# A change to a kernel

A Trainium2 kernel in Tile for eight cores. Each change is traced through the code before it is run; then its result is given, and at the end why.

## The inputs

From the reference program:

~~~python
D_MODEL = 1024
BATCH = 1
SEQ = 512
DEPTH = 2
N_A = DEPTH // 2
N_B = DEPTH - N_A
PLE_DIM = 256
SSM_WIDTH = D_MODEL
SSM_GROUP = 16
SSM_GROUPS = SSM_WIDTH // SSM_GROUP
SSM_STATE = 64
SSM_CHUNK = 128
DT_MIN = 0.001
DT_MAX = 0.1
HEAD_DIM = 64
V_DIM = 2 * HEAD_DIM
N_HEADS = D_MODEL // V_DIM
ATTN_WIDTH = N_HEADS * V_DIM
Q_BLOCK = 128
REL_BUCKETS = 32
REL_MAX_EXACT = REL_BUCKETS // 2
REL_MAX_DIST = 128
EPS = 1e-6
NEG_INF = -1e30
kernel_name = "yoco_s5_diffattn_hybrid"
_drawn_inputs = setup_float32
def setup_float32(seed: int = 0) -> dict:
    key = jax.random.key(0)
    ks = iter(jax.random.split(key, 40))
    def nrm(shape, std):
        return jax.random.normal(next(ks), shape, jnp.float32) * std
    def gain(shape):
        return 1.0 + nrm(shape, 0.02)
    E, G, P, C = SSM_WIDTH, SSM_GROUPS, SSM_STATE, SSM_GROUP
    inp = {}
    inp['x'] = nrm((BATCH, SEQ, D_MODEL), 1.0)
    inp['p'] = nrm((DEPTH, BATCH, SEQ, PLE_DIM), 1.0)
    inp['a_norm_g'] = gain((N_A, D_MODEL))
    inp['a_w_in'] = nrm((N_A, D_MODEL, 2 * E), D_MODEL ** -0.5)
    inp['a_lam_re'] = -0.5 + nrm((N_A, G, P), 0.01)
    inp['a_lam_im'] = jnp.float32(math.pi) * jnp.arange(P, dtype=jnp.float32) + nrm((N_A, G, P), 0.01)
    inp['a_log_dt'] = jax.random.uniform(next(ks), (N_A, G), jnp.float32, math.log(DT_MIN), math.log(DT_MAX))
    inp['a_b_re'] = nrm((N_A, G, P, C), (2 * C) ** -0.5)
    inp['a_b_im'] = nrm((N_A, G, P, C), (2 * C) ** -0.5)
    inp['a_c_re'] = nrm((N_A, G, C, P), 0.5)
    inp['a_c_im'] = nrm((N_A, G, C, P), 0.5)
    inp['a_d'] = nrm((N_A, E), 1.0)
    inp['a_w_glu'] = nrm((N_A, E, 2 * E), E ** -0.5)
    inp['a_w_out'] = nrm((N_A, E, D_MODEL), E ** -0.5)
    inp['kv_norm_g'] = gain((D_MODEL,))
    inp['w_k'] = nrm((D_MODEL, N_HEADS * 2 * HEAD_DIM), D_MODEL ** -0.5)
    inp['w_v'] = nrm((D_MODEL, N_HEADS * V_DIM), D_MODEL ** -0.5)
    inp['k_norm_g'] = gain((HEAD_DIM,))
    inp['b_norm_g'] = gain((N_B, D_MODEL))
    inp['b_w_in'] = nrm((N_B, D_MODEL, N_HEADS * 2 * HEAD_DIM + ATTN_WIDTH), D_MODEL ** -0.5)
    inp['b_q_norm_g'] = gain((N_B, HEAD_DIM))
    inp['b_lam_q1'] = nrm((N_B, HEAD_DIM), 0.1)
    inp['b_lam_k1'] = nrm((N_B, HEAD_DIM), 0.1)
    inp['b_lam_q2'] = nrm((N_B, HEAD_DIM), 0.1)
    inp['b_lam_k2'] = nrm((N_B, HEAD_DIM), 0.1)
    inp['b_subln_g'] = gain((N_B, V_DIM))
    inp['b_w_out'] = nrm((N_B, ATTN_WIDTH, D_MODEL), ATTN_WIDTH ** -0.5)
    inp['rel_bias'] = nrm((REL_BUCKETS, N_HEADS), 0.5)
    inp['ple_w_proj'] = nrm((DEPTH, PLE_DIM, D_MODEL), 0.5 * PLE_DIM ** -0.5)
    inp['ple_w_gate'] = nrm((DEPTH, D_MODEL, D_MODEL), D_MODEL ** -0.5)
    return inp
def setup_float32(seed=0):
    import zlib
    import numpy as np
    out = dict(_drawn_inputs(seed))
    spreads = {}
    factors = {'a_norm_g': 7.872,
     'a_lam_re': 8.0,
     'kv_norm_g': 5.733,
     'k_norm_g': 8.0,
     'b_norm_g': 5.893,
     'b_q_norm_g': 8.0,
     'b_lam_q1': 5.462,
     'b_lam_k1': 8.0,
     'b_subln_g': 8.0}
    for name, (base, spread) in spreads.items():
        noise = np.random.default_rng([zlib.crc32(name.encode()), seed]).standard_normal(out[name].shape)
        drawn = base * np.exp(spread * noise) if base else spread * noise
        out[name] = __import__('jax').numpy.asarray(drawn.astype(out[name].dtype))
    for name, factor in factors.items():
        out[name] = (out[name] * factor).astype(out[name].dtype)
    return out
def setup_inputs():
    return {k: jnp.asarray(v).astype(jnp.bfloat16) for k, v in setup_float32(0).items()}
~~~

## The kernel

This version passes the check below.

~~~python
import math
import ml_dtypes
import numpy as np
import concourse.bass as bass
import concourse.tile as tile
from concourse import mybir
F32 = mybir.dt.float32
F16 = mybir.dt.float16
BF = mybir.dt.bfloat16
A = mybir.AluOpType
AF = mybir.ActivationFunctionType
AX = mybir.AxisListType
GROUPS = [list(range(8))]
EPS = 1e-6
LAM_INIT = 0.8 - 0.6 * math.exp(-0.3)
TWO_PI = 6.283185
def input_shard_spec():
    s = ("core_a", "core_b", "hbm")
    return {
        "x": (None, s, None),
        "p": (None, None, s, None),
        "a_lam_re": (None, s, None),
        "a_lam_im": (None, s, None),
        "a_log_dt": (None, s),
        "a_b_re": (None, s, None, None),
        "a_b_im": (None, s, None, None),
        "a_c_re": (None, s, None, None),
        "a_c_im": (None, s, None, None),
        "a_d": (None, s),
        "w_k": (None, s),
        "w_v": (None, s),
        "rel_bias": (None, s),
    }
def _bucket(rel):
    n = max(rel, 0)
    if n < 16:
        return n
    nf = np.float32(n)
    v = np.log(nf / np.float32(16)) / np.float32(math.log(128 / 16)) * np.float32(16)
    return min(16 + int(np.float32(v)), 31)
def _consts():
    c = np.zeros((128, 73), np.float32)
    c[:, 0:9] = np.arange(9)[None]
    c[:, 9:73] = np.arange(1, 65)[None]
    oh = np.zeros((33, 640), np.float32)
    for x in range(640):
        rel = 511 - x
        if rel >= 0:
            oh[_bucket(rel), x] = 1
        else:
            oh[32, x] = 1
    sel = np.zeros((2, 8, 4, 128), np.float32)
    for t in range(4):
        for c_ in range(2):
            sel[:, 2 * t + c_, t, 64 * c_ : 64 * c_ + 64] = 1
    return c, oh, sel.reshape(16, 512)
def kernel(tc, ins, outs):
    nc = tc.nc
    out = outs[0]
    V, S, G, PE, SP = nc.vector, nc.scalar, nc.gpsimd, nc.tensor, nc.sync
    cst_np, oh_np, sel_np = _consts()
    cst_d = nc.inline_tensor(cst_np, name="cst")
    oh_d = nc.inline_tensor(oh_np.astype(ml_dtypes.bfloat16), name="onehot")
    sel_d = nc.inline_tensor(sel_np.astype(ml_dtypes.bfloat16), name="sel")
    id_d = nc.inline_tensor(np.eye(128).astype(ml_dtypes.bfloat16), name="ident")
    from contextlib import ExitStack
    with ExitStack() as es:
        sb = es.enter_context(tc.sbuf_pool(name="sb", bufs=1))
        rot = es.enter_context(tc.sbuf_pool(name="rot", bufs=2))
        ps = es.enter_context(tc.psum_pool(name="ps", bufs=4))
        psS = es.enter_context(tc.psum_pool(name="psS", bufs=1))
        dr = es.enter_context(tc.tile_pool(name="dr", bufs=1, space=bass.MemoryType.DRAM))
        es.enter_context(nc.allow_non_contiguous_dma(reason="small parameter layouts"))
        es.enter_context(nc.allow_low_precision(reason="fp16 activations"))
        def bank(name, shape=None, dt=F32):
            return ps.tile(shape or [128, 512], dt, name=name, tag="b")
        ET = mybir.EngineType
        es.enter_context(
            tc.manual_schedule(engines={ET.Activation, ET.SP, ET.PE, ET.DVE, ET.Pool})
        )
        I32 = mybir.dt.int32
        AG = dict(repeat="R p f -> S p R f")
        A2A = dict(rearrange="R p S f -> S p R f")
        def open_(dsts, stream):
            cm = tc.collective(replica_groups=GROUPS, shared_outs=dsts, sems=len(dsts), stream=stream)
            return cm, cm.__enter__(), dsts
        def send_(opened, srcs, between=None, **kw):
            cm, cc, dsts = opened
            incs = []
            for d, s_, rs in zip(dsts, srcs, cc.sems):
                if incs and between:
                    between()
                incs.append(cc.remote_dma_broadcast_einops(d, s_, remote_sem=rs, **kw))
            for d, rs, inc in zip(dsts, cc.sems, incs):
                cc.wait_inc(rs, inc, acquire=[d])
            cm.__exit__(None, None, None)
        xt0 = sb.tile([128, 2, 8, 4, 64], F16, name="xt0")
        yallt = sb.tile([128, 2, 8, 256], F16, name="yallt")
        yall = [yallt[:, h] for h in range(2)]
        y2a = sb.tile([128, 8, 64], F16, name="y2a")
        xallt = sb.tile([128, 2, 8, 4, 64], F16, name="xallt")
        xall = [xallt[:, h] for h in range(2)]
        stall = sb.tile([128, 8, 2, 64], F16, name="stall")
        o2a = sb.tile([128, 8, 64], F16, name="o2a")
        V1 = sb.tile([16, 128], BF, name="V1")
        ldt = sb.tile([4, 2], BF, name="ldt")
        cst = sb.tile([128, 73], F32, name="cst")
        bt = sb.tile([128, 2, 4, 16], BF, name="bt")
        ct_n = sb.tile([128, 2, 64], BF, name="ct_n")
        xo = sb.tile([64, 1024], BF, name="xo")
        idb = sb.tile([128, 128], BF, name="idb")
        SP.dma_start(out=xo[:], in_=ins["x"][0])
        S.dma_start(out=idb[:], in_=id_d[:, :])
        SP.dma_start(out=V1[0:4, :], in_=ins["a_lam_re"][0].rearrange("(q g) p -> q (g p)", g=2))
        SP.dma_start(out=V1[4:8, :], in_=ins["a_lam_im"][0].rearrange("(q g) p -> q (g p)", g=2))
        S.dma_start(out=V1[8:16, :], in_=ins["a_norm_g"][0].rearrange("(k p) -> k p", p=128))
        G.dma_start(out=ldt[:], in_=ins["a_log_dt"][0, :].rearrange("(q g) -> q g", g=2))
        G.dma_start(out=cst[:], in_=cst_d[:, :])
        c0 = open_([xt0[:, h].rearrange("p r k t -> p r (k t)") for h in range(2)], "c0")
        pid = SP.partition_id()
        wuz = sb.tile([128, 8, 2, 128], BF, name="wuz", tag="wa")
        win = ins["a_w_in"][0].rearrange("(k p) n -> p k n", p=128)
        for h in range(2):
            SP.dma_start(out=wuz[:, :, h], in_=win[:, :, bass.ds(pid * 128 + 1024 * h, 128)])
        for r, nm in enumerate(("a_c_re", "a_c_im")):
            SP.dma_start(out=ct_n[:, r], in_=ins[nm][0].rearrange("g c p -> (g c) p"))
        for r, nm in enumerate(("a_b_re", "a_b_im")):
            SP.dma_start(out=bt[:, r], in_=ins[nm][0].rearrange("(q g) p c -> (g p) q c", g=2))
        wproj = sb.tile([128, 2, 2, 1024], BF, name="wproj")
        V2 = sb.tile([20, 128], BF, name="V2")
        rb = sb.tile([33, 1], BF, name="rb")
        lv = sb.tile([1, 4, 64], BF, name="lv")
        V.memset(rb[:], -1e30)
        two = lambda ap: ap.unsqueeze(1).to_broadcast([1, 2, 64])
        SP.dma_start(out=V2[0:8, :], in_=ins["kv_norm_g"].rearrange("(k p) -> k p", p=128))
        SP.dma_start(out=V2[8:16, :], in_=ins["b_norm_g"][0].rearrange("(k p) -> k p", p=128))
        SP.dma_start(out=V2[16:17, :], in_=ins["b_subln_g"][0:1, :])
        SP.dma_start(out=V2[17:18, :].rearrange("o (h d) -> o h d", h=2), in_=two(ins["b_q_norm_g"][0:1, :]))
        SP.dma_start(out=V2[18:19, :].rearrange("o (h d) -> o h d", h=2), in_=two(ins["k_norm_g"][:].unsqueeze(0)))
        SP.dma_start(out=V2[19:20, :], in_=ins["a_d"][0:1, :])
        SP.dma_start(out=rb[0:32, :], in_=ins["rel_bias"][:, :])
        dum = sb.tile([128, 1], F32, name="dum")
        V.memset(dum[:], 1.0)
        dum2 = sb.tile([128, 1], F32, name="dum2")
        def preload(f):
            S.activation(dum2[:], dum[:], f)
        preload(AF.Exp)
        W = sb.tile([128, 2, 9, 2, 16, 4], F16, name="W")
        KB = sb.tile([128, 8, 128], F16, name="KB")
        XW = sb.tile([128, 2, 8, 4, 2, 16], F16, name="XW")
        id16 = sb.tile([128, 128], F16, name="id16")
        ones = sb.tile([128, 128], BF, name="ones")
        bones = sb.tile([128, 128], BF, name="bones")
        k64 = sb.tile([1, 128], BF, name="k64")
        G.memset(W[:], 0.0)
        G.memset(KB[:], 0.0)
        V.memset(XW[:], 0.0)
        wm = sb.tile([128, 512], BF, name="wm")
        V.memset(wm[:], 0.0)
        V.memset(ones[:], 1.0)
        V.memset(k64[:], 64.0)
        mgc = sb.tile([128, 2], F32, name="mgc")
        V.memset(mgc[:, 0:1], 0.25 * TWO_PI)
        V.memset(bones[:], 0.0)
        V.memset(bones[0:64, 0:64], 1.0)
        V.memset(bones[64:128, 64:128], 1.0)
        S4 = [psS.tile([128, 512], F32, name=f"S4{i}", tag=f"S4{i}") for i in range(4)]
        wbank = [S4[0][:]]
        def warm(n):
            for _ in range(n):
                PE.matmul(wbank[0], lhsT=ones[:], rhs=wm[:], start=True, stop=True)
        ncst = cst[:, 0:9]
        mcst = cst[:, 9:73]
        ssx = sb.tile([64, 1], F32, name="ssx")
        rsx = sb.tile([64, 1], F32, name="rsx")
        junk = rot.tile([128, 1024], BF, name="junk", tag="big")
        xn = sb.tile([64, 1024], F16, name="xn")
        ldw = sb.tile([4, 2, 64], BF, name="ldw")
        V.tensor_copy(ldw[:], ldt[:].unsqueeze(2).to_broadcast([4, 2, 64]))
        V.scalar_tensor_tensor(junk[0:64, :], xo[:], 1.0, xo[:], A.mult, A.mult, accum_out=ssx[:])
        vps = bank("vps", [128, 20], BF)
        warm(3)
        PE.transpose(vps[:, 0:16], V1[:], idb[0:16, 0:16])
        PE.transpose(vps[:, 16:20], ldw[:].rearrange("q g p -> q (g p)"), idb[0:4, 0:4])
        warm(6)
        pv = sb.tile([128, 20], F32, name="pv")
        V.tensor_copy(pv[:], vps[:])
        V.tensor_copy(id16[:], idb[:])
        lr, li, g_a, ld = pv[:, 0:4], pv[:, 4:8], pv[:, 8:16], pv[:, 16:20]
        dt_ = sb.tile([128, 4], F32, name="dt_")
        S.activation(dt_[:], ld, AF.Exp)
        aa = sb.tile([128, 4], F32, name="aa")
        th = sb.tile([128, 4], F32, name="th")
        na = sb.tile([128, 9, 4], F32, name="na")
        mg = sb.tile([128, 9, 4], F32, name="mg")
        MAGIC = 12582912.0
        angS = sb.tile([128, 2, 36], F32, name="angS")
        rndS = sb.tile([128, 2, 36], F32, name="rndS")
        bc_n = lambda ap: ap.unsqueeze(2).to_broadcast([128, 9, 4])
        bc_q = lambda ap: ap.unsqueeze(1).to_broadcast([128, 9, 4])
        angSv = angS[:, 0].rearrange("p (n q) -> p n q", n=9)
        hvx = sb.tile([64, 1], F32, name="hvx")
        ntx = sb.tile([64, 1], F32, name="ntx")
        V.tensor_scalar(ssx[:], ssx[:], 1.0 / 1024, EPS, A.mult, A.add)
        V.tensor_tensor(aa[:], lr, dt_[:], A.mult)
        V.scalar_tensor_tensor(th[:], li, 1.0 / (2 * math.pi), dt_[:], A.mult, A.mult)
        V.tensor_scalar(rsx[:].bitcast(I32), ssx[:].bitcast(I32), -0.5, 1597463007.0, A.mult, A.add)
        V.tensor_tensor(na[:], bc_n(ncst), bc_q(aa[:]), A.mult)
        V.tensor_tensor(angSv, bc_n(ncst), bc_q(th[:]), A.mult)
        V.tensor_scalar(hvx[:], ssx[:], -0.5, None, A.mult)
        V.tensor_scalar(angS[:, 1], angS[:, 0], 0.25, None, A.add)
        V.scalar_tensor_tensor(ntx[:], rsx[:], rsx[:], hvx[:], A.mult, A.mult)
        V.tensor_scalar(rndS[:], angS[:], MAGIC, -MAGIC, A.add, A.add)
        V.scalar_tensor_tensor(rsx[:], ntx[:], 1.5, rsx[:], A.add, A.mult)
        V.tensor_tensor(angS[:], angS[:], rndS[:], A.subtract)
        V.scalar_tensor_tensor(ntx[:], rsx[:], rsx[:], hvx[:], A.mult, A.mult)
        S.activation(mg[:], na[:], AF.Exp)
        preload(AF.Sin)
        scS = sb.tile([128, 2, 36], F32, name="scS")
        S.activation(scS[:], angS[:], AF.Sin, scale=TWO_PI)
        t8 = sb.tile([128, 4], F32, name="t8")
        t8r = sb.tile([128, 4], F32, name="t8r")
        G.tensor_scalar(t8[:], th[:], 8.0, None, A.mult)
        G.tensor_scalar(t8r[:], t8[:], MAGIC, -MAGIC, A.add, A.add)
        G.tensor_tensor(t8[:], t8[:], t8r[:], A.subtract)
        ang = sb.tile([128, 2, 256], F32, name="ang")
        rnd = sb.tile([128, 2, 256], F32, name="rnd")
        G.tensor_tensor(
            ang[:, 0].rearrange("p (q k) -> p q k", q=4),
            t8[:].unsqueeze(2).to_broadcast([128, 4, 64]),
            mcst.unsqueeze(1).to_broadcast([128, 4, 64]),
            A.mult,
        )
        G.tensor_scalar(rnd[:, 0], ang[:, 0], MAGIC, -MAGIC, A.add, A.add)
        fm = sb.tile([128, 8, 4], F32, name="fm")
        nr, den, f1, f2, f3, f4, fr, fi = (fm[:, i] for i in range(8))
        V.tensor_tensor(f1, lr, lr, A.mult)
        V.scalar_tensor_tensor(rsx[:], ntx[:], 1.5, rsx[:], A.add, A.mult)
        V.tensor_tensor(f2, li, li, A.mult)
        V.tensor_scalar(xn[:], xo[:], rsx[:], None, A.mult)
        V.tensor_tensor(den, f1, f2, A.add)
        V.reciprocal(den, den)
        pw = sb.tile([128, 2, 36], F32, name="pw")
        V.tensor_tensor(
            pw[:], scS[:], mg[:].rearrange("p n q -> p (n q)").unsqueeze(1).to_broadcast([128, 2, 36]), A.mult
        )
        Ai = pw[:, 0].rearrange("p (n q) -> p n q", n=9)
        Ar = pw[:, 1].rearrange("p (n q) -> p n q", n=9)
        pws = sb.tile([128, 3, 9, 4], F16, name="pws")
        xh0 = [sb.tile([128, 4, 64], F16, name=f"xh0{h}") for h in range(2)]
        xtp = [bank(f"xtp{h}", [128, 4, 64], F16) for h in range(2)]
        for k in range(8):
            PE.transpose(xtp[k // 4][:, k % 4], xn[:, k * 128 : (k + 1) * 128], id16[0:64, 0:64])
        warm(3)
        V.tensor_tensor(
            xh0[0][:], xtp[0][:], g_a[:, 0:4].unsqueeze(2).to_broadcast([128, 4, 64]), A.mult
        )
        for k in range(4):
            S.mul(xh0[1][:, k], xtp[1][:, k], g_a[:, 4 + k : 5 + k])
        S.mul(pws[:, 0], Ar, 1.0 / 64)
        S.mul(pws[:, 1], Ai, -1.0 / 64)
        S.mul(pws[:, 2], Ar, -1.0 / 64)
        V.tensor_scalar(nr, Ar[:, 1], -1.0, None, A.add)
        V.tensor_tensor(f2, Ai[:, 1], li, A.mult)
        V.tensor_tensor(f1, nr, lr, A.mult)
        V.tensor_tensor(f3, Ai[:, 1], lr, A.mult)
        V.tensor_tensor(f4, nr, li, A.mult)
        V.tensor_tensor(f1, f1, f2, A.add)
        V.tensor_tensor(f3, f3, f4, A.subtract)
        V.scalar_tensor_tensor(fr, f1, 64.0, den, A.mult, A.mult)
        V.scalar_tensor_tensor(fi, f3, 64.0, den, A.mult, A.mult)
        R = sb.tile([128, 4, 2, 64], F32, name="R")
        def rot_setup():
            G.tensor_copy(
                R[:].rearrange("p q r k -> p q (r k)"),
                mg[:, 8].unsqueeze(2).to_broadcast([128, 4, 128]),
            )
            G.memset(R[:, :, :, 0:1], 0.0)
            G.tensor_tensor(ang[:, 0], ang[:, 0], rnd[:, 0], A.subtract)
        send_(c0, [xh0[h][:].rearrange("p k t -> p (k t)") for h in range(2)], between=rot_setup, **AG)
        c1 = open_(yall, "c1")
        wg = sb.tile([128, 8, 2, 128], BF, name="wg")
        pt = sb.tile([64, 2, 256], BF, name="pt")
        wout = sb.tile([128, 8, 1024], BF, name="wout", tag="wo")
        wgate = sb.tile([128, 8, 1024], BF, name="wgate", tag="wgt")
        wkv = sb.tile([128, 8, 2, 128], BF, name="wkv")
        wqz = sb.tile([128, 8, 2, 128], BF, name="wqz")
        oh = sb.tile([33, 640], BF, name="oh")
        sel = sb.tile([16, 512], BF, name="sel")
        S.copy(pt[0:1, 0, 0:1], xh0[1][0:1, 3, 63:64])
        SP.dma_start(out=pt[:], in_=ins["p"][:, 0].rearrange("l t d -> t l d"))
        wglu = ins["a_w_glu"][0].rearrange("(k p) n -> p k n", p=128)
        for h in range(2):
            SP.dma_start(out=wg[:, :, h], in_=wglu[:, :, bass.ds(pid * 128 + 1024 * h, 128)])
        wo_r = ins["a_w_out"][0].rearrange("(k p) n -> p k n", p=128)
        wgt_r = ins["ple_w_gate"][0].rearrange("(k p) n -> p k n", p=128)
        for h in range(2):
            SP.dma_start(out=wout[:, 4 * h : 4 * h + 4], in_=wo_r[:, 4 * h : 4 * h + 4])
        SP.dma_start(out=oh[:], in_=oh_d[:, :])
        for i, nm in enumerate(("b_lam_q1", "b_lam_k1", "b_lam_q2", "b_lam_k2")):
            SP.dma_start(out=lv[:, i], in_=ins[nm][0:1, :])
        SP.dma_start(out=sel[:], in_=sel_d[:, :])
        sc = sb.tile([128, 3, 4, 64], F16, name="sc")
        scf = sc[:].rearrange("p s q k -> p s (q k)")
        ctp = bank("ctp", [128, 2, 128], BF)
        for r in range(2):
            PE.transpose(ctp[0:64, r], ct_n[:, r], idb[:])
            PE.transpose(ctp[64:128, r], ct_n[:, r], idb[:])
        CP = sb.tile([128, 2, 16, 4], BF, name="CP")
        for g2 in range(2):
            pr = slice(64 * g2, 64 * g2 + 64)
            S.copy(
                CP[pr].rearrange("p r c q -> p r q c"),
                ctp[pr].rearrange("p r (q g c) -> p r q g c", q=4, g=2)[:, :, :, g2],
            )
        S.activation(ang[:, 1], ang[:, 0], AF.Abs)
        S.activation(scf[:, 0], ang[:, 0], AF.Sin, scale=TWO_PI)
        S.activation(scf[:, 1], ang[:, 1], AF.Sin, scale=-TWO_PI, bias=mgc[:, 0:1])
        S.activation(scf[:, 2], ang[:, 0], AF.Sin, scale=-TWO_PI)
        gg = sb.tile([128, 7, 8, 4], F32, name="gg")
        b8 = lambda ap: ap.unsqueeze(1).to_broadcast([128, 8, 4])
        V.tensor_tensor(gg[:, 3], Ar[:, 0:8], b8(fr), A.mult)
        V.tensor_tensor(gg[:, 4], Ai[:, 0:8], b8(fi), A.mult)
        V.tensor_tensor(gg[:, 5], Ar[:, 0:8], b8(fi), A.mult)
        V.tensor_tensor(gg[:, 6], Ai[:, 0:8], b8(fr), A.mult)
        V.tensor_tensor(gg[:, 0], gg[:, 3], gg[:, 4], A.subtract)
        V.tensor_tensor(gg[:, 1], gg[:, 5], gg[:, 6], A.add)
        V.tensor_scalar(gg[:, 2], gg[:, 1], -1.0, None, A.mult)
        TX = sb.tile([128, 4, 8, 4, 16], F16, name="TX")
        def cprod(eng, dst, coef, mat, n):
            eng.tensor_tensor(
                dst,
                coef.unsqueeze(3).to_broadcast([128, n, 4, 16]),
                mat.unsqueeze(1).to_broadcast([128, n, 4, 16]),
                A.mult,
            )
        def cadd(eng, dst, T, r):
            for g2 in range(2):
                pr = slice(64 * g2, 64 * g2 + 64)
                eng.tensor_tensor(
                    dst[pr, r, :, :, g2].rearrange("p n q c -> p (n q) c"),
                    T[pr, 2 * r].rearrange("p n q c -> p (n q) c"),
                    T[pr, 2 * r + 1].rearrange("p n q c -> p (n q) c"),
                    A.add,
                )
        XS = sb.tile([128, 2, 8, 128], F16, name="XS")
        def xs_transpose(xp, r, n0, n1):
            for n in range(n0, n1):
                PE.transpose(xp[:, n - n0], XW[:, r, n].rearrange("p q g c -> p (q g c)"), id16[:])
        def wprod(eng, dst, coef, mat):
            eng.tensor_tensor(
                dst,
                coef.unsqueeze(2).to_broadcast([128, 9, 16, 4]),
                mat.unsqueeze(1).to_broadcast([128, 9, 16, 4]),
                A.mult,
            )
        def wadd(eng, r):
            for g2 in range(2):
                pr = slice(64 * g2, 64 * g2 + 64)
                eng.tensor_tensor(
                    W[pr, r, :, g2].rearrange("p n c q -> p n (c q)"),
                    TW[pr, 2 * r].rearrange("p n c q -> p n (c q)"),
                    TW[pr, 2 * r + 1].rearrange("p n c q -> p n (c q)"),
                    A.add,
                )
        TW = sb.tile([128, 4, 9, 16, 4], F16, name="TW", tag="wb")
        cprod(G, TX[:, 3], gg[:, 1], bt[:, 0], 8)
        cprod(G, TX[:, 2], gg[:, 0], bt[:, 1], 8)
        wprod(G, TW[:, 0], pws[:, 0], CP[:, 0])
        wprod(G, TW[:, 1], pws[:, 1], CP[:, 1])
        wadd(G, 0)
        cprod(V, TX[:, 0], gg[:, 0], bt[:, 0], 8)
        cprod(V, TX[:, 1], gg[:, 2], bt[:, 1], 8)
        cadd(V, XW, TX, 0)
        cadd(V, XW, TX, 1)
        wprod(V, TW[:, 2], pws[:, 2], CP[:, 1])
        warm(4)
        pu = bank("pu")
        def pu_half(h):
            for k in range(4 * h, 4 * h + 4):
                PE.matmul(pu[:], lhsT=wuz[:, k, 0], rhs=xt0[:, k // 4, :, k % 4], start=k == 0, stop=k == 7)
        u = sb.tile([128, 8, 64], F16, name="u")
        pu_half(0)
        xp0 = bank("xp0", [128, 8, 128], F16)
        xs_transpose(xp0, 0, 0, 8)
        S.copy(XS[:, 0], xp0[:])
        pu_half(1)
        V.tensor_copy(u[:], pu[:].rearrange("p (k j) -> p j k", j=8))
        xp1 = [bank(f"xp1{h}", [128, 4, 128], F16) for h in range(2)]
        for h in range(2):
            xs_transpose(xp1[h], 1, 4 * h, 4 * h + 4)
        S.copy(XS[:, 1, 0:4], xp1[0][:])
        V.tensor_copy(XS[:, 1, 4:8], xp1[1][:])
        wprod(V, TW[:, 3], pws[:, 1], CP[:, 0])
        wadd(V, 1)
        for r in range(2):
            for j in range(8):
                for q in range(4):
                    rows = slice(32 * q, 32 * q + 32)
                    PE.matmul(
                        S4[q][:, r * 64 : r * 64 + 64],
                        lhsT=XS[rows, r, 7 - j],
                        rhs=u[rows, j],
                        start=j == 0,
                        stop=j == 7,
                    )
        Sv = sb.tile([128, 4, 2, 64], F16, name="Sv")
        for q in range(4):
            S.copy(Sv[:, q].rearrange("p r k -> p (r k)"), S4[q][:, 0:128])
        preload(AF.Gelu_apprx_tanh)
        P1 = sb.tile([128, 4, 2, 64], F16, name="P1")
        P2 = sb.tile([128, 4, 2, 64], F16, name="P2")
        gt = sb.tile([128, 4, 2, 64], F16, name="gt")
        H = sb.tile([128, 4, 2, 64], F16, name="H")
        Q1 = sb.tile([128, 4, 2, 64], F16, name="Q1")
        Q2 = sb.tile([128, 4, 2, 64], F16, name="Q2")
        def hv(t_, h):
            return t_[:, 2 * h : 2 * h + 2]
        def fl(t_, h):
            return hv(t_, h).rearrange("p q r k -> p (q r k)")
        def rotate(d1, d2, src, h):
            sch = sc[:, :, 2 * h : 2 * h + 2]
            V.tensor_tensor(hv(d2, h)[:, :, 0], hv(src, h)[:, :, 1], sch[:, 0], A.mult)
            V.tensor_tensor(hv(d2, h)[:, :, 1], hv(src, h)[:, :, 0], sch[:, 2], A.mult)
            V.tensor_tensor(
                hv(d1, h), hv(src, h), sch[:, 1].unsqueeze(2).to_broadcast([128, 2, 2, 64]), A.mult
            )
        rotate(P1, P2, Sv, 0)
        rotate(P1, P2, Sv, 1)
        V.tensor_tensor(hv(P1, 0), hv(P1, 0), hv(P2, 0), A.add)
        V.tensor_tensor(hv(P1, 1), hv(P1, 1), hv(P2, 1), A.add)
        V.tensor_tensor_scan(fl(gt, 0), fl(R, 0), fl(P1, 0), 0.0, A.mult, A.add)
        V.tensor_tensor_scan(fl(gt, 1), fl(R, 1), fl(P1, 1), 0.0, A.mult, A.add)
        rotate(Q1, Q2, gt, 0)
        V.tensor_tensor(hv(H, 0), hv(Q1, 0), hv(Q2, 0), A.subtract)
        rotate(Q1, Q2, gt, 1)
        V.tensor_tensor(hv(H, 1), hv(Q1, 1), hv(Q2, 1), A.subtract)
        vp2 = bank("vp2", [128, 20], BF)
        PE.transpose(vp2[:], V2[:], idb[0:20, 0:20])
        pv2 = sb.tile([128, 20], F32, name="pv2")
        S.copy(pv2[:], vp2[:])
        g_kv, g_b = pv2[:, 0:8], pv2[:, 8:16]
        g_sub, g_q, g_k, dcol = (pv2[:, 16 + i : 17 + i] for i in range(4))
        pz = bank("pz")
        def pz_part(k0, k1):
            for k in range(k0, k1):
                PE.matmul(pz[:], lhsT=wuz[:, k, 1], rhs=xt0[:, k // 4, :, k % 4], start=k == 0, stop=k == 7)
        pz_part(0, 5)
        kp = bank("kp", [128, 8, 32])
        for q in range(4):
            for r in range(2):
                PE.matmul(
                    kp[32 * q : 32 * q + 32],
                    lhsT=XW[:, r, 0, q].rearrange("p g c -> p (g c)"),
                    rhs=W[:, r, 0:8, :, :, q].rearrange("p n g c -> p n (g c)"),
                    start=r == 0,
                    stop=r == 1,
                )
        pz_part(5, 8)
        for q in range(4):
            rows = slice(32 * q, 32 * q + 32)
            S.copy(KB[rows, :, 32 * q : 32 * q + 32], kp[rows])
        did = sb.tile([128, 128], F16, name="did")
        G.tensor_scalar(did[:], id16[:], dcol, None, A.mult)
        G.tensor_tensor(KB[:, 0], KB[:, 0], did[:], A.add)
        tz = sb.tile([128, 512], F32, name="tz", tag="f2a")
        S.activation(tz[:], pz[:], AF.Tanh, scale=0.5)
        yp = bank("yp", [128, 8, 64])
        for tau in range(8):
            PE.matmul(
                yp[:, tau:8], lhsT=KB[:, tau], rhs=u[:, 0 : 8 - tau], start=tau == 0, stop=False,
                skip_group_check=True,
            )
        for q2 in range(2):
            for r in range(2):
                for j in range(8):
                    for q in (2 * q2, 2 * q2 + 1):
                        PE.matmul(
                            yp[32 * q : 32 * q + 32, j, 1:64],
                            lhsT=W[:, r, j + 1, :, :, q].rearrange("p g c -> p (g c)"),
                            rhs=H[:, q, r, 0:63],
                            start=False,
                            stop=(q2 == 1 and r == 1 and j == 7),
                            skip_group_check=True,
                        )
        y = [sb.tile([128, 256], F16, name=f"y{h}") for h in range(2)]
        for h in range(2):
            S.activation(
                y[h][:].rearrange("p (k j) -> p j k", j=8), yp[:, :, 32 * h : 32 * h + 32], AF.Gelu_apprx_tanh
            )
        send_(c1, [y[h][:] for h in range(2)], **AG)
        c2 = open_([y2a[:]], "c2")
        zz = sb.tile([128, 512], F32, name="zz", tag="f2b")
        V.scalar_tensor_tensor(zz[:], tz[:], 1.0, pz[:], A.add, A.mult)
        def transpose_own(dst, src, n, ident, dt):
            tp = bank("tpo", [128, n, 64], dt)
            for k in range(n):
                PE.transpose(tp[:, k], src[:, k * 128 : (k + 1) * 128], ident[0:64, 0:64])
            S.copy(dst, tp[:])
        xoT = sb.tile([128, 8, 64], BF, name="xoT")
        transpose_own(xoT[:], xo[:], 8, idb, BF)
        pTt = []
        for l in range(2):
            pT = sb.tile([128, 2, 64], BF, name=f"pT{l}")
            transpose_own(pT[:], pt[:, l], 2, idb, BF)
            pTt.append(pT)
        pp = [sb.tile([128, 8, 64], F16, name=f"pp{l}") for l in range(2)]
        def ple_proj(l):
            pps = bank("pps", [128, 8, 64])
            for c in range(8):
                for k in range(2):
                    PE.matmul(
                        pps[:, c],
                        lhsT=wproj[:, l, k, c * 128 : (c + 1) * 128],
                        rhs=pTt[l][:, k],
                        start=k == 0,
                        stop=k == 1,
                    )
            S.mul(pp[l][:], pps[:], 0.5)
        warm(3)
        line = sb.tile([128, 640], BF, name="line")
        for h in range(2):
            lp = bank("lp", [128, 320])
            PE.matmul(
                lp[:], lhsT=rb[:].to_broadcast([33, 128]), rhs=oh[:, 320 * h : 320 * h + 320],
                start=True, stop=True,
            )
            S.copy(line[:, 320 * h : 320 * h + 320], lp[:])
        S.copy(wproj[0:1, 0, 0, 0:1], line[0:1, 639:640])
        SP.dma_start(out=wproj[:, 0], in_=ins["ple_w_proj"][0].rearrange("(k p) n -> p k n", p=128))
        SP.dma_start(out=wgate[:, 0:3], in_=wgt_r[:, 0:3])
        scr = dr.tile([128 * 640], BF, name="scr")
        TB = sb.tile([128, 512], BF, name="TB")
        skew = scr[127 : 127 + 128 * 639].rearrange("(p f) -> p f", f=639)[:, 0:512]
        lp2 = sb.tile([1, 2, 64], F32, name="lp2")
        V.tensor_tensor(lp2[:], lv[:, 0::2], lv[:, 1::2], A.mult)
        lse = sb.tile([1, 2], F32, name="lse")
        V.reduce_sum(lse[:], lp2[:], axis=AX.X)
        gsub = sb.tile([128, 1], F32, name="gsub")
        V.tensor_scalar(gsub[:], g_sub, 0.5 * (1.0 - LAM_INIT), None, A.mult)
        gq8 = sb.tile([128, 1], F32, name="gq8")
        V.tensor_scalar(gq8[:], g_q, 0.125, None, A.mult)
        y2 = sb.tile([128, 8, 64], F16, name="y2")
        y2f = y2[:].rearrange("p s f -> p (s f)")
        for h in range(2):
            pgb = bank("pgb", [128, 256])
            pga = bank("pga", [128, 256])
            for k in range(8):
                PE.matmul(pgb[:], lhsT=wg[:, k, 1], rhs=yall[h][:, k], start=k == 0, stop=k == 7)
            for k in range(8):
                PE.matmul(pga[:], lhsT=wg[:, k, 0], rhs=yall[h][:, k], start=k == 0, stop=k == 7)
            tb = rot.tile([128, 256], F32, name="tb")
            S.activation(tb[:], pgb[:], AF.Tanh, scale=0.5)
            ts_ = slice(256 * h, 256 * h + 256)
            V.scalar_tensor_tensor(tb[:], tb[:], 1.0, zz[:, ts_], A.add, A.mult)
            V.scalar_tensor_tensor(y2f[:, ts_], tb[:], 0.25, pga[:], A.mult, A.mult)
        ple_proj(0)
        warm(5)
        send_(c2, [y2[:]], **A2A)
        c3 = open_([xall[h].rearrange("p r k t -> p r (k t)") for h in range(2)], "c3")
        V.tensor_copy(wgate[0:1, 3, 0:1], y2[0:1, 7, 63:64])
        SP.dma_start(out=wgate[:, 3:4], in_=wgt_r[:, 3:4])
        SP.dma_start(out=wgate[:, 4:8], in_=wgt_r[:, 4:8])
        SP.dma_start(out=scr[:].rearrange("(p f) -> p f", f=640), in_=line[:])
        SP.dma_start(out=wkv[:, :, 0, :], in_=ins["w_k"].rearrange("(k p) n -> p k n", p=128))
        bwin = ins["b_w_in"][0].rearrange("(k p) n -> p k n", p=128)
        SP.dma_start(out=wqz[:, :, 0], in_=bwin[:, :, bass.ds(pid * 128, 128)])
        wkvf = sb.tile([128, 8, 2, 128], F16, name="wkvf")
        wqzf = sb.tile([128, 8, 2, 128], F16, name="wqzf", tag="wb")
        def square64(sq, xs, h):
            S.activation(sq[:, 4 * h : 4 * h + 4], xs, AF.Square)
        def sumsq64(sp_, sq, h):
            for c in range(4 * h, 4 * h + 4):
                PE.matmul(sp_[:], lhsT=ones[:], rhs=sq[:, c], start=c == 0, stop=c == 7)
        def meansq64(sp_, name):
            ms = sb.tile([128, 64], F32, name=name + "ms")
            V.tensor_scalar(ms[:], sp_[:], 1.0 / 1024, EPS, A.mult, A.add)
            return ms
        def mm64(o_, w, act, c0, c1):
            for c in range(c0, c1):
                for k in range(8):
                    PE.matmul(
                        o_[:, c - c0],
                        lhsT=w[:, k, c * 128 : (c + 1) * 128],
                        rhs=act[:, k],
                        start=k == 0,
                        stop=k == 7,
                    )
        def layer_tail(res, wo, act, wgt, l, name, x2, final):
            ppl = pp[l]
            x1 = sb.tile([128, 8, 64], F16, name=name + "x1", tag="tx1")
            sq = sb.tile([128, 8, 64], BF, name=name + "sq1", tag="tsq")
            nss = bank(name + "ss", [128, 64])
            for h in range(2):
                cs = slice(4 * h, 4 * h + 4)
                po = bank(name + "po", [128, 4, 64])
                mm64(po, wo, act, 4 * h, 4 * h + 4)
                V.tensor_tensor(x1[:, cs], po[:], res(h), A.add)
                square64(sq, x1[:, cs], h)
            sumsq64(nss, sq, 0)
            xp_ = sb.tile([128, 8, 64], F16, name=name + "xp", tag="txp")
            G.tensor_tensor(xp_[:], x1[:], ppl[:], A.add)
            pgs = [bank(name + "pg", [128, 4, 64]) for h in range(2)]
            for kh in range(2):
                for c in range(8):
                    for k in range(4 * kh, 4 * kh + 4):
                        PE.matmul(
                            pgs[c // 4][:, c % 4], lhsT=wgt[:, k, c * 128 : (c + 1) * 128], rhs=x1[:, k],
                            start=k == 0 and c % 4 == 0, stop=k == 7, skip_group_check=True,
                        )
                    if kh == 0 and c == 3:
                        sumsq64(nss, sq, 1)
            ms = meansq64(nss, name + "n1")
            rs = sb.tile([128, 64], F32, name=name + "n1r")
            hv_ = sb.tile([128, 64], F32, name=name + "hv")
            nt_ = sb.tile([128, 64], F32, name=name + "nt")
            V.tensor_scalar(hv_[:], nss[:], -0.5 / 1024, -0.5 * EPS, A.mult, A.add)
            V.tensor_scalar(rs[:].bitcast(I32), ms[:].bitcast(I32), -0.5, 1597463007.0, A.mult, A.add)
            for _ in range(2):
                V.tensor_tensor(nt_[:], rs[:], rs[:], A.mult)
                V.tensor_tensor(nt_[:], nt_[:], hv_[:], A.mult)
                V.scalar_tensor_tensor(rs[:], nt_[:], 1.5, rs[:], A.add, A.mult)
            if x2 is None:
                final.base(xp_)
                warm(4)
            else:
                warm(6)
            ths = []
            for h in range(2):
                gt_ = rot.tile([128, 4, 64], F32, name=name + "gt", tag="tgt")
                th_ = rot.tile([128, 4, 64], F16, name=name + "th", tag="tth")
                V.tensor_tensor(gt_[:], pgs[h][:], rs[:].unsqueeze(1).to_broadcast([128, 4, 64]), A.mult)
                S.activation(th_[:], gt_[:], AF.Tanh, scale=0.5)
                ths.append(th_)
            for h in range(2):
                cs = slice(4 * h, 4 * h + 4)
                V.tensor_tensor(ths[h][:], ths[h][:], ppl[:, cs], A.mult)
                if x2 is not None:
                    V.tensor_tensor(x2[h], ths[h][:], xp_[:, cs], A.add)
                else:
                    final(h, ths[h])
        x2t = [sb.tile([128, 4, 64], F16, name=f"x2t{h}") for h in range(2)]
        layer_tail(
            lambda h: xoT[:, 4 * h : 4 * h + 4], wout, y2a, wgate, 0, "A", [x2t[0][:], x2t[1][:]], None
        )
        send_(c3, [x2t[h][:].rearrange("p k t -> p (k t)") for h in range(2)], **AG)
        c3s = open_([stall[:].rearrange("p r s t -> p r (s t)")], "c3s")
        def fold(eng, dst, src, g, i, k0, k1):
            eng.tensor_tensor(
                dst[:, k0:k1, i], src[:, k0:k1, i], g[:, k0:k1].unsqueeze(2).to_broadcast([128, k1 - k0, 128]), A.mult
            )
        sq2 = sb.tile([128, 8, 64], BF, name="sq2", tag="tsq")
        n2ss = bank("n2ss", [128, 64])
        for h in range(2):
            square64(sq2, x2t[h][:], h)
            sumsq64(n2ss, sq2, h)
        preload(AF.Sqrt)
        warm(3)
        fold(V, wkvf, wkv, g_kv, 0, 0, 4)
        ms2 = meansq64(n2ss, "n2")
        iv2 = sb.tile([128, 64], F32, name="iv2")
        st = sb.tile([128, 2, 64], F16, name="st")
        V.reciprocal(iv2[:], ms2[:])
        V.tensor_scalar(st[:, 1].bitcast(BF), ms2[:], EPS, None, A.mult)
        S.activation(st[:, 0], iv2[:], AF.Sqrt)
        S.copy(wkv[0:1, 0, 1, 0:1], st[0:1, 0, 0:1])
        SP.dma_start(out=wkv[:, :, 1, :], in_=ins["w_v"].rearrange("(k p) n -> p k n", p=128))
        SP.dma_start(out=TB[:], in_=skew)
        SP.dma_start(out=wqz[:, :, 1], in_=bwin[:, :, bass.ds(pid * 128 + 1024, 128)])
        send_(c3s, [st[:].rearrange("p s t -> p (s t)")], **AG)
        for k in range(4, 8):
            G.tensor_scalar(wqzf[:, k, 0], wqz[:, k, 0], g_b[:, k : k + 1], None, A.mult)
        c4 = open_([o2a[:]], "c4")
        r2all = stall[:, :, 0]
        e2row = stall[0:1, :, 1].bitcast(BF)
        fold(V, wqzf, wqz, g_b, 0, 0, 4)
        fold(V, wkvf, wkv, g_kv, 0, 4, 8)
        e2c = sb.tile([1, 512], BF, name="e2c")
        V.tensor_copy(e2c[:].rearrange("o (r t) -> o r t", r=8), e2row)
        fold(V, wkvf, wkv, g_kv, 1, 0, 4)
        fold(V, wkvf, wkv, g_kv, 1, 4, 8)
        wout2 = sb.tile([128, 8, 1024], BF, name="wout2", tag="wo")
        wgate2 = sb.tile([128, 8, 1024], BF, name="wgate2", tag="wgt")
        SP.dma_start(out=wout2[:], in_=ins["b_w_out"][0].rearrange("(k p) n -> p k n", p=128))
        SP.dma_start(out=wproj[:, 1], in_=ins["ple_w_proj"][1].rearrange("(k p) n -> p k n", p=128))
        SP.dma_start(out=wgate2[:], in_=ins["ple_w_gate"][1].rearrange("(k p) n -> p k n", p=128))
        o2 = sb.tile([128, 8, 64], F16, name="o2")
        o2f = o2[:].rearrange("p s f -> p (s f)")
        stt, scr_ps = {}, {}
        lo, hi, al = slice(0, 256), slice(256, 512), slice(0, 512)
        pk, pq = bank("pk"), bank("pq")
        sqs = [sb.tile([128, 512], BF, name=nm + "sq") for nm in "kq"]
        raw = [sb.tile([128, 512], F32, name=nm + "raw", tag=t) for nm, t in (("k", "f2a"), ("q", "f2b"))]
        for h in range(2):
            for i, (o_, w) in enumerate(((pk, wkvf), (pq, wqzf))):
                for k in range(4):
                    PE.matmul(
                        o_[:], lhsT=w[:, 4 * h + k, 0], rhs=xall[h][:, :, k],
                        start=h + k == 0, stop=h == 1 and k == 3,
                    )
                if h == 1:
                    S.activation(sqs[i][:], o_[:], AF.Square)
        def proj(o_, w, k0, k1):
            for k in range(k0, k1):
                PE.matmul(o_[:], lhsT=w[:, k, 1], rhs=xall[k // 4][:, :, k % 4], start=k == 0, stop=k == 7)
        kqss = bank("kqss", [128, 16])
        for t in range(4):
            PE.matmul(
                kqss[:, 4 * t : 4 * t + 4], lhsT=e2c[:, 128 * t : 128 * t + 128], rhs=k64[:, 0:4], start=t == 0,
                stop=False, skip_group_check=True,
            )
        def kq_sums(i):
            for t in range(4):
                PE.matmul(
                    kqss[:, 4 * t + 2 * i : 4 * t + 2 * i + 2], lhsT=sqs[i][:, 128 * t : 128 * t + 128],
                    rhs=bones[:, 0:128:64], start=False, stop=True, skip_group_check=True,
                )
        ivn = [sb.tile([128, 8], F32, name=f"ivn{i}") for i in range(2)]
        rn = [sb.tile([128, 8], F32, name=f"rn{i}") for i in range(2)]
        rhl = [sb.tile([128, 2, 8], BF, name=f"rhl{i}") for i in range(2)]
        rTs = [sb.tile([16, 128], BF, name=f"rTs{i}") for i in range(2)]
        kT = sb.tile([128, 512], F16, name="kT")
        qT = sb.tile([128, 512], F16, name="qT")
        pvt = bank("pvt")
        rT = bank("rT", [16, 2, 128], BF)
        vT = sb.tile([128, 8, 64], F16, name="vT")
        def rnorm(i):
            V.reciprocal(
                ivn[i][:].rearrange("p (t c) -> p t c", t=4),
                kqss[:].rearrange("p (t i c) -> p t i c", t=4, i=2)[:, :, i],
            )
            S.activation(rhl[i][:, 0], ivn[i][:], AF.Sqrt, scale=64.0)
            S.activation(rn[i][:], ivn[i][:], AF.Sqrt, scale=64.0)
            V.tensor_tensor(rhl[i][:, 1], rn[i][:], rhl[i][:, 0], A.subtract)
        def rspread(i):
            PE.transpose(rT[:, i], rhl[i][:].rearrange("p h n -> p (h n)"), idb[:])
            V.tensor_copy(rTs[i][:], rT[:, i])
        def rrows(i):
            for t in range(4):
                PE.matmul(
                    S4[2 + i][:, 128 * t : 128 * t + 128],
                    lhsT=sel[:, 128 * t : 128 * t + 128], rhs=rTs[i][:], start=True, stop=True,
                )
        def score_bias(St, b):
            for c in range(2):
                PE.matmul(
                    St[c], lhsT=idb[:], rhs=TB[:, 384 - 128 * b : 512], start=True, stop=False, skip_group_check=True
                )
        St3 = [S4[c][:] for c in range(2)]
        St2 = [S4[2 + c][:, 0:384] for c in range(2)]
        kq_sums(0)
        rnorm(0)
        proj(pvt, wkvf, 0, 2)
        S.mul(raw[0][:], pk[:], g_k)
        kq_sums(1)
        rnorm(1)
        S.mul(raw[1][:], pq[:], gq8[:])
        S.activation(lse[:], lse[:], AF.Exp)
        score_bias(St3, 3)
        rspread(0)
        proj(pvt, wkvf, 2, 4)
        rspread(1)
        rrows(0)
        proj(pvt, wkvf, 4, 5)
        rrows(1)
        proj(pvt, wkvf, 5, 8)
        V.tensor_tensor(kT[:], raw[0][:], S4[2][:], A.mult)
        for hs in (hi, lo):
            V.tensor_tensor(qT[:, hs], raw[1][:, hs], S4[3][:, hs], A.mult)
        V.tensor_tensor(vT[:], pvt[:].rearrange("p (r t) -> p r t", r=8), r2all, A.mult)
        for k in range(8):
            S.mul(wqzf[:, k, 1], wqz[:, k, 1], g_b[:, k : k + 1])
        nl1 = sb.tile([1, 1], F32, name="nl1")
        nl2 = sb.tile([1, 2], BF, name="nl2")
        nlam = sb.tile([128, 1], F32, name="nlam")
        G.tensor_tensor(nl1[:], lse[:, 1:2], lse[:, 0:1], A.subtract)
        G.tensor_scalar(nl1[:], nl1[:], -LAM_INIT, None, A.add)
        G.tensor_copy(nl2[:, 0:1], nl1[:])
        G.tensor_tensor(nl2[:, 1:2], nl1[:], nl2[:, 0:1], A.subtract)
        def scores(St, b):
            n = 128 * (b + 1)
            qs = slice(128 * b, 128 * b + 128)
            for c in range(2):
                d_ = slice(64 * c, 64 * c + 64)
                PE.matmul(St[c], lhsT=qT[d_, qs], rhs=kT[d_, 0:n], start=False, stop=True, skip_group_check=True)
            scr_ps[b] = St
        scores(St3, 3)
        score_bias(St2, 2)
        scores(St2, 2)
        pvb = bank("pvb")
        pv_ = pvb[:].bitcast(F16)[:, 0:512].rearrange("p (t d) -> p t d", t=4)
        vv = sb.tile([128, 4, 128], F16, name="vv")
        for t in range(4):
            PE.transpose(pv_[:, t], vT[:, 2 * t : 2 * t + 2].rearrange("p r t -> p (r t)"), id16[:])
        S.copy(vv[:], pv_)
        z_ = sb.tile([128, 8, 64], F32, name="z_")
        zf = z_[:].rearrange("p r t -> p (r t)")
        e_ = sb.tile([128, 512], F32, name="e_", tag="f2c")
        zz2 = sb.tile([128, 512], F32, name="zz2")
        SM = sb.tile([128, 4, 2], F32, name="SM")
        RR = sb.tile([128, 4, 2], F32, name="RR")
        rat = sb.tile([128, 4], F32, name="rat")
        SSO = sb.tile([128, 6, 4], F32, name="SSO")
        def exps(b):
            n = 128 * (b + 1)
            nm, St = stt[b], scr_ps[b]
            E = sb.tile([128, 2, n], F16, name=f"E{b}")
            for c in range(2):
                S.activation(
                    E[:, c], St[c], AF.Exp, bias=nm[:, c : c + 1], accum_out=SM[:, b, c : c + 1]
                )
            stt[b] = E
        def probs(b):
            n = 128 * (b + 1)
            E = stt[b]
            P = rot.tile([128, 512], BF, name="P")
            V.scalar_tensor_tensor(P[:, 0:n], E[:, 1], rat[:, b : b + 1], E[:, 0], A.mult, A.add)
            tp = S4[0 if b % 2 else 2][:].bitcast(BF)[:, 0:512].rearrange("p (k q) -> p k q", k=4)
            for kb in range(b + 1):
                PE.transpose(tp[:, kb], P[:, kb * 128 : kb * 128 + 128], idb[:])
            stt[b] = tp
        def pv_copy(b, copy):
            tp = stt[b]
            PT = rot.tile([128, 4, 128], BF, name="PT")
            copy(PT[:, 0 : b + 1], tp[:, 0 : b + 1])
            for kb in range(b + 1):
                PE.matmul(op[b], lhsT=PT[:, kb], rhs=vv[:, kb], start=kb == 0, stop=kb == b)
        def squares(b):
            sq = rot.tile([128, 128], BF, name="osq")
            S.activation(sq[:], op[b], AF.Square, accum_out=SSO[:, 0, b : b + 1])
        s10 = bank("s10")
        pz2 = bank("pz2")
        s1 = [s10, bank("s11")]
        St1 = [s1[c][:, 0:256] for c in range(2)]
        St0 = [s1[c][:, 256:384] for c in range(2)]
        op = {3: S4[1][:, 0:128], 2: S4[3][:, 0:128], 1: pvb[:, 256:384], 0: s1[1][:, 384:512]}
        for b, St in ((1, St1), (0, St0)):
            score_bias(St, b)
            scores(St, b)
        nlp = pvb[:, 384:385]
        for i in range(2):
            PE.matmul(nlp, lhsT=ones[0:1, :], rhs=nl2[:, i : i + 1], start=i == 0, stop=i == 1)
        proj(pz2, wqzf, 0, 8)
        def max_part(b, c):
            if c == 0:
                stt[b] = sb.tile([128, 2], F32, name=f"nm{b}")
            V.tensor_reduce(stt[b][:, c : c + 1], scr_ps[b][c], axis=AX.X, op=A.max, negate=True)
        def recip(b):
            V.reciprocal(RR[:, b, 1:2], SM[:, b, 1:2])
        def ratio(b):
            V.scalar_tensor_tensor(rat[:, b : b + 1], RR[:, b, 1:2], nlam[:], SM[:, b, 0:1], A.mult, A.mult)
        max_part(3, 0)
        max_part(3, 1)
        exps(3)
        max_part(2, 0)
        max_part(2, 1)
        exps(2)
        V.tensor_copy(nlam[:], nlp[:])
        recip(3)
        max_part(1, 0)
        ratio(3)
        max_part(1, 1)
        exps(1)
        probs(3)
        recip(2)
        max_part(0, 0)
        ratio(2)
        max_part(0, 1)
        exps(0)
        probs(2)
        pv_copy(3, S.copy)
        recip(1)
        V.tensor_tensor(z_[:], pz2[:].rearrange("p (r t) -> p r t", r=8), r2all, A.mult)
        ratio(1)
        probs(1)
        pv_copy(2, S.copy)
        S.activation(e_[:], zf, AF.Tanh, scale=0.5)
        G.tensor_scalar(e_[:], e_[:], 1.0, gsub[:], A.add, A.mult)
        G.tensor_tensor(zz2[:], e_[:], zf, A.mult)
        preload(AF.Sqrt)
        squares(3)
        recip(0)
        ratio(0)
        pv_copy(1, V.tensor_copy)
        probs(0)
        squares(2)
        pv_copy(0, V.tensor_copy)
        squares(1)
        squares(0)
        ss_, el, l0, r_ = (SSO[:, i] for i in range(4))
        V.tensor_copy(l0, SM[:, :, 0])
        V.scalar_tensor_tensor(el, l0, 128.0 * EPS, l0, A.mult, A.mult)
        warm(6)
        V.tensor_tensor(r_, ss_, el, A.add)
        V.reciprocal(r_, r_)
        S.activation(r_, r_, AF.Sqrt, scale=128.0)
        on = sb.tile([128, 4, 128], F16, name="on")
        for b in (0, 1, 2, 3):
            if b % 2:
                S.mul(on[:, b], op[b], r_[:, b : b + 1])
            else:
                V.tensor_scalar(on[:, b], op[b], r_[:, b : b + 1], None, A.mult)
        oT = [bank(f"oT{h}", [128, 2, 128], F16) for h in range(2)]
        for b in range(4):
            PE.transpose(oT[b // 2][:, b % 2], on[:, b], id16[:])
        for h in range(2):
            qs = slice(256 * h, 256 * h + 256)
            V.tensor_tensor(o2f[:, qs], oT[h][:].rearrange("p b q -> p (b q)"), zz2[:, qs], A.mult)
        send_(c4, [o2[:]], **A2A)
        preload(AF.Tanh)
        ple_proj(1)
        warm(4)
        fin = [sb.tile([64, 512], BF, name=f"fin{h}") for h in range(2)]
        tpf = []
        def flip(h, src, first):
            for c in range(4):
                PE.matmul(
                    tpf[h][:, 128 * c : 128 * c + 128], lhsT=src[:, c], rhs=id16[:], start=first and c == 0,
                    stop=not first, skip_group_check=True,
                )
        def finish(h, gate):
            flip(h, gate, False)
            (S.copy if h == 0 else V.tensor_copy)(fin[h][:], tpf[h][:])
        def base(xp_):
            tpf.extend(bank(f"tpf{i}", [64, 512]) for i in range(2))
            for h in range(2):
                flip(h, xp_[:, 4 * h : 4 * h + 4], True)
        finish.base = base
        layer_tail(lambda h: x2t[h][:], wout2, o2a, wgate2, 1, "B", None, finish)
        fallt = sb.tile([64, 2, 8, 512], BF, name="fallt", tag="wo")
        fall = [fallt[:, h] for h in range(2)]
        c5 = open_(fall, "c5")
        send_(c5, [fin[h][:] for h in range(2)], **AG)
        outr = out[0].rearrange("(r p) d -> p r d", p=64)
        for h in range(2):
            SP.dma_start(out=outr[:, :, 512 * h : 512 * h + 512], in_=fall[h])
~~~

## The check

Each version is built for the chip and then run in the instruction-level simulator with its race detector on. The run must end, and the outputs must be finite and agree with the reference within bounds. A version can fail by a data race, a semaphore race, a deadlock, NaN or inf, wrong values, a read of memory that it has not written, or a refusal by the build. The simulator fills memory that was never written with NaN and refuses most reads of bytes that still belong to an earlier tile. Tile gives a tile its slot at its first write; tiles of one tag take their slots in the order in which the code first writes them, while other ready work may be reordered; a deadlock over slots is found when the kernel is built.

## Change 1, to the kernel above

~~~diff
--- before.py
+++ after.py
@@ -4,6 +4,7 @@
 import concourse.bass as bass
 import concourse.tile as tile
 from concourse import mybir
+from concourse.replica_groups import PhysicalAddress, get_dma_mask_from_physical, logical_to_physical_core_id
 F32 = mybir.dt.float32
 F16 = mybir.dt.float16
 BF = mybir.dt.bfloat16
@@ -929,8 +930,21 @@
         layer_tail(lambda h: x2t[h][:], wout2, o2a, wgate2, 1, "B", None, finish)
         fallt = sb.tile([64, 2, 8, 512], BF, name="fallt", tag="wo")
         fall = [fallt[:, h] for h in range(2)]
-        c5 = open_(fall, "c5")
-        send_(c5, [fin[h][:] for h in range(2)], **AG)
+        with tc.collective(replica_groups=GROUPS, shared_outs=fall, sems=2, stream="c5") as c5:
+            for arm in tc.SwitchCoreId([ET.Pool], n=128):
+                rank = arm.logical % 8
+                first = arm.logical - rank
+                chip = [logical_to_physical_core_id(first + r) for r in range(8)]
+                to = PhysicalAddress.from_phys(chip[0])
+                masks = [get_dma_mask_from_physical(c, chip[0]) for c in chip]
+                for h in range(2):
+                    c5.remote_dma(
+                        fall[h][:, rank], fin[h][:], remote_sem=c5.sems[h],
+                        pid=to.pnc, routing_id=to.rid, dma_engine_mask=masks[rank],
+                    )
+                if rank == 0:
+                    for h in range(2):
+                        c5.wait_inc(c5.sems[h], sum(m.bit_count() for m in masks), acquire=[fall[h]])
         outr = out[0].rearrange("(r p) d -> p r d", p=64)
         for h in range(2):
             SP.dma_start(out=outr[:, :, 512 * h : 512 * h + 512], in_=fall[h])
~~~

### Trace

1. The diff, in order.
 - Import hunk: three new names, `PhysicalAddress`, `get_dma_mask_from_physical` and `logical_to_physical_core_id`. No buffer is touched.
 - Removed: `c5 = open_(fall, "c5")` and `send_(c5, [fin[h][:] for h in range(2)], **AG)`. With them go two broadcasts, and the two `cc.wait_inc(rs, inc, acquire=[d])` that `send_` ran on every core.
 - Added: a `tc.collective` with the same group, outputs, two semaphores and stream "c5", and inside it a `tc.SwitchCoreId([ET.Pool], n=128)`. Each arm issues two `remote_dma` from `fin[h]` to `fall[h][:, rank]`. Two waits stand under `if rank == 0`.
 - Unchanged but affected: `fallt` (tag "wo", pool `sb` with bufs=1) and the two final `SP.dma_start(out=outr..., in_=fall[h])`.

2. The arms by hand. Logical 0: `rank` = 0, `first` = 0, `chip` = physical ids of 0..7, and `to` is chip[0]. Logical 3: `rank` = 3, `first` = 0, `to` is again chip[0]. Logical 7: `rank` = 7, same `to`. Logical 8: `rank` = 0, `first` = 8, which is another chip's group; with `GROUPS = [list(range(8))]` the run uses logicals 0 to 7. The destination core is therefore one core for all eight arms: rank 0's.

3. Shapes. `fall[h]` is `fallt[:, h]`, shape [64, 8, 512], and `fall[h][:, rank]` is [64, 512]. `fin[h]` is [64, 512] BF. They agree: 1024 bytes per partition in each. The eight ranks fill slots 0, 1, ..., 7 of `fall[h]`, which are disjoint, so two senders do not name the same bytes. Together they cover all 8 × 512 elements per half on rank 0. That matches the old layout `S p R f`, where R carried the source rank. Rank 0's content is right if everything lands.

4. Do the sources exist in time? `finish` writes `fin[0]` by `S.copy` and `fin[1]` by `V.tensor_copy` from `tpf[h]`, both before the sends in program order. Tile tracks reads after writes on tiles, and `fin` is a tile with its own name and bufs=1. `remote_dma` from SBUF to SBUF touches no PSUM, so Pool's lack of a PSUM port does not matter.

5. Does rank 0's wait cover both halves? `c5.wait_inc(c5.sems[h], sum(m.bit_count() for m in masks), acquire=[fall[h]])` sums the bit counts of the eight masks, where `masks[r]` is the mask that rank r uses in its `dma_engine_mask=masks[rank]`. If each participating engine posts one increment, sender r contributes `masks[r].bit_count()`, and the sum is met only when all eight have landed. The Trainium skill's page on DMA says each participating engine's last descriptor is an ordered +1, and that an intermediate count tells nothing about which bytes landed. The full sum is awaited, and each half has a semaphore of its own, so a half 1 increment cannot satisfy a half 0 wait. How `remote_dma` itself counts is not printed. On what is printed, the sum is consistent.

6. Could a remote write hit rank 0 while it still reads `wout2`? `fallt` shares tag "wo" with `wout` and `wout2`. Its size is 2·8·512·2 = 16384 bytes per partition, and `wout2` is 8·1024·2 = 16384: the same slot. Rank 0's `mm64(po, wo, act, ...)` in layer B reads `wout2`. The collective names `fall` in `shared_outs`, as the old `open_` did, and the readiness handshake belongs to that opening. No printed line changes it, so nothing new is seen here on rank 0. Space does not grow either, since no tile is added.

7. Now ranks 1 to 7. Which line writes `fall` there? In the old code `remote_dma_broadcast_einops` with `repeat="R p f -> S p R f"` delivered to every core S. In the new code every arm's `pid=to.pnc, routing_id=to.rid` names chip[0]. Take rank 3: it sends its own `fin` away, and no other rank sends to it. Not even its own slot `fall[h][:, 3]` is written locally, because its copy goes to chip[0] as well. No other line in the kernel writes `fallt`. So on ranks 1 to 7 all 2 × 8 slots of `fall` receive no write.

8. Are those bytes then read? The closing loop stands outside the switch and has no rank condition: `SP.dma_start(out=outr[:, :, 512 * h : 512 * h + 512], in_=fall[h])`. For h = 0 and h = 1 each core, rank 3 included, reads 64 partitions × 8 × 512 elements of `fall[h]`. Does some wait hold it for ever? Rank 3's arm has no `wait_inc`, so nothing waits for an increment that is not coming; SP may proceed once its dependency on Pool's arm is met. No hang follows from that.

9. What do the bytes hold on rank 3? The slot of tag "wo" was last filled by `SP.dma_start(out=wout2[:], in_=ins["b_w_out"]...)`, 128 partitions × 16384 bytes. `fallt` covers partitions 0–63 of it, all 16384 bytes. They are therefore neither fresh nor NaN: they are `wout2`'s weights, finite BF values belonging to an earlier tile. The check states that most reads of bytes still belonging to an earlier tile are refused. The read in step 8 is such a read, on every schedule, on seven of eight cores.

10. Would it otherwise show as values? If the read were let through, `out` on ranks 1 to 7 would hold `b_w_out` weights instead of the result, which is finite and wrong. Which cores' outputs are compared is not printed. A comparison of rank 0's output alone would not see it, but the read comes before any comparison. NaN is not the expected sign, as the slot was written by `wout2`.

11. Semaphores on ranks 1 to 7: `c5.sems[h]` receives no increments and has no wait there, so no two increments compete. On rank 0 this collective's increments come only from this stream. Nothing in the printed lines makes a semaphore race.

12. Weighing. Rank 0 looks sound: disjoint slots, matching shapes, full counts. The certain fault is that ranks 1 to 7 no longer receive `fall` while the unconditional store still reads it from a slot whose last contents are `wout2`. That ranks above wrong values, which would follow only if the read were accepted. What remains open is whether the simulator applies ownership on all eight cores, or treats `shared_outs` as a write on each. The forecast is a refused read of another tile's data at the final `SP.dma_start`.

Verdict before the run: it reads memory that it has not written, or goes out of bounds (chance of passing: 22 in 100).

### Result

The version read memory that it had not written, or went out of bounds.

~~~text
concourse.bass_interp.WorkerFailure: Worker process crashed during simulation: 2 (exit code 1), 3 (exit code 1), 4 (exit code 1), 5 (exit code 1), 6 (exit code 1), 7 (exit code 1)
Worker 2 raised RuntimeError: Attempt to read data for sbuf tensor fallt_1437 (id: 186) accessed memory that's potentially conflicting with
- wout2_959 (line 683, id: 123)
(The other workers' errors are in this exception's `raised`, and on stderr.)
~~~

## Why change 1 failed

Another version passed the same check. Against the failing version:

~~~diff
--- before.py
+++ after.py
@@ -946,5 +946,6 @@
                     for h in range(2):
                         c5.wait_inc(c5.sems[h], sum(m.bit_count() for m in masks), acquire=[fall[h]])
         outr = out[0].rearrange("(r p) d -> p r d", p=64)
-        for h in range(2):
-            SP.dma_start(out=outr[:, :, 512 * h : 512 * h + 512], in_=fall[h])
+        with tc.If(pid == 0):
+            for h in range(2):
+                SP.dma_start(out=outr[:, :, 512 * h : 512 * h + 512], in_=fall[h])
~~~

The rule comes from the check, and the message applies it: most reads of bytes that still belong to an earlier tile are refused.

Every arm sets `to = PhysicalAddress.from_phys(chip[0])`, so all eight cores push `fin[h]` into rank 0's `fall[h][:, rank]`. On ranks 1 to 7 no printed line writes `fallt`. In the first kernel the broadcast with `repeat="R p f -> S p R f"` filled every core's `fall` before the same store.

`fallt` has tag "wo" in a pool with bufs=1. `wout2` held that slot before: 8·1024·2 = 16384 bytes per partition, equal to 2·8·512·2.

The closing `SP.dma_start(... in_=fall[h])` runs on every core. Off rank 0 it reads `wout2`'s bytes, and worker 2's message names exactly that pair. The list has workers 2 to 7; why worker 8 is absent is not shown.

No wait holds the store for ever. After the join it waits for the largest announced count, to which the join pads the other arms, so off rank 0 the wait is met although no data arrives.

`with tc.If(pid == 0):` confines the store to the core whose eight slots all arrive, so the bad read is gone rather than hidden. Other cores then store no result.

On a chip (not run) the failing code would write `b_w_out` weights into `out` from the other cores; whether anything uses those copies is not printed.

The trace in hindsight. Steps 7 to 9 decided it: one destination, an unconditional store, and `wout2` in the slot. The message confirms this cause. The 16384-byte sizes and the eight disjoint slots recount correctly.

Step 11 is false in "`c5.sems[h]` receives no increments and has no wait there": the store after the join waits for the largest count over the arms, and the join pads ranks 1 to 7 up to it. Step 8's "nothing waits for an increment that is not coming" misses that same wait; its finding of no hang stands.

Step 9's "seven of eight cores" fits the code, but the message lists six workers.

Step 12's doubt whether `shared_outs` counts as a write is settled: it did not on the listed workers. Steps 5 and 6 left the increment count and the readiness handshake on unprinted behaviour.

To carry over. When a broadcast to all cores is replaced by sends to one core, check every later read of the destination on the cores that no longer receive it, and name the tile that last held its slot there.
